# A change to a kernel

A Trainium2 kernel in raw Bass. Each change is traced through the code before it is run; then its result is given, and at the end why.

## The inputs

From the reference program:

~~~python
D_MODEL = 2048
BATCH = 1
SEQ = 256
DEPTH = 2
N_MIXERS = 2
N_RET_LAYERS = (DEPTH + 1) // 2
N_GDN_LAYERS = DEPTH // 2
N_MEM = 256
MIX_WIDTH = 2 * D_MODEL
TOK_WIDTH = 3 * MIX_WIDTH // 4
MEM_WIDTH = MIX_WIDTH - TOK_WIDTH
QK_HEAD_DIM = 128
N_QK_HEADS = TOK_WIDTH // 256
QK_WIDTH = N_QK_HEADS * QK_HEAD_DIM
RET_V_HEAD_DIM = TOK_WIDTH // N_QK_HEADS
GDN_V_HEAD_DIM = 128
N_GDN_V_HEADS = TOK_WIDTH // GDN_V_HEAD_DIM
GDN_GQA = N_GDN_V_HEADS // N_QK_HEADS
MEM_HEADS = 4
MEM_HEAD_DIM = MEM_WIDTH // MEM_HEADS
CONV_WIDTH = 4
CHUNK = 64
ROPE_BASE = 10000.0
CONV_CH = 2 * QK_WIDTH + TOK_WIDTH
RET_COLS = CONV_CH + MEM_WIDTH + MIX_WIDTH
GDN_COLS = RET_COLS + 2 * N_GDN_V_HEADS
DEEPNORM_ALPHA = (2.0 * DEPTH) ** 0.25
DEEPNORM_BETA = (8.0 * DEPTH) ** -0.25
LN_EPS = 1e-5
NORM_EPS = 1e-6
DEPTH_2 = 1
MIX_WIDTH_2 = D_MODEL
POOL_WIDTH = MIX_WIDTH_2 // 2
POOL_WINDOWS = (2, 4, 8, 16)
POOL_GROUP = POOL_WIDTH // len(POOL_WINDOWS)
HGRN_HEAD_DIM = 128
def setup_inputs(seed=0):
    out = dict(first_inputs(seed))
    for name, value in second_inputs(seed + 1).items():
        if name != "x":
            out[name + "_2"] = value
    return out
def setup_inputs(seed=0):
    import zlib
    import numpy as np
    out = dict(_drawn_inputs(seed))
    spreads = {}
    factors = {'ret_norm_g': 8.0,
     'gdn_norm_g': 21.652,
     'pool_b_2': 5.017,
     'mem': 3.738,
     'w_mem_kv': 3.703}
    for name, (base, spread) in spreads.items():
        noise = np.random.default_rng([zlib.crc32(name.encode()), seed]).standard_normal(out[name].shape)
        drawn = base * np.exp(spread * noise) if base else spread * noise
        out[name] = jnp.asarray(drawn.astype(out[name].dtype))
    for name, factor in factors.items():
        out[name] = (out[name] * factor).astype(out[name].dtype)
    return out
~~~

## The kernel

This version passes the check below. Parts that the changes do not touch are left out, as marked.

~~~python
import math
from contextlib import ExitStack
import numpy as np
import concourse.bass as bass
from concourse import mybir
P = 128
SEQ, D = 256, 2048
TT = SEQ // P
MIX = 2 * D
TOK = 3 * MIX // 4
MEMW = MIX - TOK
QKW = TOK // 2
CONV = 2 * QKW + TOK
NVH = TOK // P
COL = 512
KB = 4
# ... lines 17 to 19 left out
BR = GROUPS + MGROUPS
# ... lines 21 to 25 left out
FFG = FF // COL
LEVELS = [2 ** i for i in range(7)]
WINDOWS = (2, 4, 8, 16)
TWO_PI = 2 * math.pi
TURN_PARTS = (6.28125, 1.9350051879882812e-03, 3.0199159819567e-07)
# ... lines 31 to 37 stand in the diff
C_POOL = C_DEC + 12 * 2 * P
C_ALL = C_POOL + 4 * 3 * P
def shape_constants():
    c = np.zeros((P, C_ALL), np.float64)
    i = np.arange(P)
# ... lines 43 to 50 stand in the diff
    for h in range(12):
        lg = math.log1p(-2.0 ** (-5 - h))
        at = C_DEC + h * 2 * P
        rel = (col - row).astype(float)
        c[:, at:at + P] = np.where(rel >= 0, np.exp(lg * np.maximum(rel, 0)), 0) * QSCALE
        c[:, at + P:at + 2 * P] = np.exp(lg * (rel + P)) * QSCALE
    for n, w in enumerate(WINDOWS):
        at = C_POOL + n * 3 * P
# ... lines 59 to 64 left out
PHASES = [
# ... lines 66 to 68 left out
    ("ret", GROUPS, [["o0"], ["o1"], ["s0", "ba"], ["s1", "bb"]]),
    ("att0", MGROUPS, [["ba"], ["bb"], ["s0", "o0"], ["s1", "o1"]]),
    ("mem1", 1, turned_fills()),
    ("kv1", 1, [[], [], [], []]),
# ... lines 73 to 82 stand in the diff
    ("hgrn", 2, [
        ["qa", "fa", "d0"] + [f"l{s}" for s in LEVELS[0::2]] + ["o0"],
        ["qb", "fb", "d1"] + [f"l{s}" for s in LEVELS[1::2]] + ["o1"],
        ["x", "ba"], ["bb"]]),
# ... lines 87 to 90 left out
def fill(phase, step, g=0):
    for bank in range(4):
        before = 0
        for name, rounds, steps in PHASES:
            if name == phase and step in steps[bank]:
                return bank, g * len(steps[bank]) + (before + steps[bank].index(step) + 1)
            before += rounds * len(steps[bank])
    raise KeyError((phase, step))
# ... lines 99 to 113 left out
W_GDN = W_KV1 + 4
# ... lines 115 to 117 left out
B_L1, B_HG, B_MLP = BR, 2 * BR, 2 * BR + 4
def build(nc, x_in, mem_in, pos_in, w_ret, ret_g, w_gdn, conv_w, a_log, dt_bias, gdn_g, w_kv, w_out,
# ... lines 120 to 122 left out
    ALU, ACT, AX = mybir.AluOpType, mybir.ActivationFunctionType, mybir.AxisListType
    ds = bass.ds
    with ExitStack() as ctx:
        def sb(name, cols, dt=f32):
            return ctx.enter_context(nc.sbuf_tensor(name, [P, cols], dt))
# ... lines 128 to 139 left out
        cst = sb("cst", C_MAIN)
# ... lines 141 to 146 left out
        n0, n1 = sb("n0", 1024), sb("n1", 1024)
        zs, br = sb("zs", 1024), sb("br", 1024)
        cb = sb("cb", 4 * (SEQ + 3))
        cv, sq = sb("cv", 1024), sb("sq", 1024)
        kn, vn, st = sb("kn", COL), sb("vn", COL), sb("st", COL)
# ... lines 152 to 158 stand in the diff
            return small[:, 130 + 2 * n:132 + 2 * n]
        def level_mask(n):
            return cst[:, C_LV + n * P:C_LV + (n + 1) * P]
        accs = [psum(f"acc{p}") for p in range(2)]
# ... lines 163 to 167 left out
        sub_used = sem("sub_used")
        wide_taken = sem("wide_taken")
# ... lines 170 to 174 left out
        signals = {
# ... lines 176 to 194 left out
            "out_squares": "sums of squares of a tile's heads",
# ... lines 196 to 207 left out
            "lb_arg": "argument of the lower bound",
            "lb_ready": "the lower bound",
            "lev_arg": "log decays of a level",
            "lev_exp": "decays of a level",
            "lev_ready": "decayed q and k of a level",
# ... lines 213 to 219 stand in the diff
            "pool_hi": "high part of a pooled group",
            "pool_in": "a pooled group's operand",
            "pool_loaded": "pooling's bands and maps",
            "pool_mapped": "a pooled group",
# ... lines 224 to 244 left out
        def _(sp):
# ... lines 246 to 357 left out
        def _(pe):
# ... lines 359 to 436 left out
            def take(phase, step, g=0):
                b, n = fill(phase, step, g)
                if not (isinstance(n, int) and n == 1):
                    pe.wait_ge(emptied[b], n - 1)
                return bank[b], filled[b]
# ... lines 442 to 448 left out
            def turn_natural(phase, steps, g, src):
                for n, step in enumerate(steps):
                    turn(phase, step, g, lambda k, t: src[:, t * COL + (2 * n + k) * P:t * COL + (2 * n + k + 1) * P])
# ... lines 452 to 477 left out
            def branch(phase, g, b):
                pe.wait_ge(s["branch_ready"], b + 1)
                turn_natural(phase, ("ba", "bb"), g, br)
# ... lines 481 to 492 left out
            def ret_out(g):
                pe.wait_ge(wide_taken, 2 * (W_RET + 3 * g + 2))
# ... lines 495 to 502 left out
            def gdn_gates():
# ... lines 504 to 506 left out
                for k in range(16):
# ... lines 508 to 511 left out
                    mm = pe.matmul(dst[0:n, 0:SEQ], w_h, h, start=False, stop=k == 15)
                mm.then_inc(done, 1)
# ... lines 514 to 520 left out
            def gdn_sums():
                n = 2 * NVH
                pe.wait_ge(s["g_ready"], 1)
                for step, lhs in (("cum", tri), ("last", ones[:, :])):
                    dst, done = take("gates", step)
                    pe.matmul(dst[:, 0:n], lhs, gates[:, 0:n], start=True, stop=True).then_inc(done, 1)
                dst, done = take("gates", "turned")
# ... lines 528 to 536 stand in the diff
                    pairs(step, g, off)
                dst, done = take("gdn", "kn", g)
                for h in range(2):
                    at = COL + h * SEQ
                    tr = pe.transpose(dst[:, h * P:(h + 1) * P], cv[:, at:at + P], ident)
                tr.then_inc(done, 1)
            def pairs(step, g, off):
                dst, done = take("gdn", step, g)
                for t in range(TT):
                    for h in range(2):
                        at = h * SEQ + t * P
                        mm = pe.matmul(dst[:, (2 * t + h) * P:(2 * t + h + 1) * P], cv[:, COL + at:COL + at + P],
                                       cv[:, off + at:off + at + P], start=True, stop=True)
                mm.then_inc(done, 1)
            def gdn_queries(g):
                pe.wait_ge(s["squared"], 2 * g + 2)
                dst, done = take("gdn", "ss", g)
                for n, off in enumerate((COL, 0)):
                    for t in range(TT):
                        for h in range(2):
                            at = off + h * SEQ + t * P
# ... lines 558 to 588 stand in the diff
                    mm.then_inc(done, 1)
            def gdn_v(g):
                pe.wait_ge(wide_taken, 2 * (W_GDN + 3 * g + 2))
                turn_natural("gdn", ("va", "vb"), g, n1)
            def gdn_v_back(g, t):
                pe.wait_ge(s["silu_done"], 3 * g + 3)
# ... lines 595 to 598 left out
            def per_head(step, g, lhs, rhs):
                dst, done = take("gdn", step, g)
                for hh in range(4):
                    mm = pe.matmul(dst[:, hh * P:(hh + 1) * P], lhs(hh), rhs[:, hh * P:(hh + 1) * P], start=True, stop=True)
                mm.then_inc(done, 1)
            def gdn_run(g, n):
                if n == 0:
                    in_place("gdn", "n64_0", g)
                    per_head("vn0", g, lambda hh: head(0, ui, hh), n1[:, 0:COL])
                if n == 1:
                    pe.wait_ge(s["tail_ready"], g + 1)
                    in_place("gdn", "kn", g)
                    dst, done = take("gdn", "st", g)
                    for h in range(2):
                        mm = pe.matmul(dst[:, h * SEQ:(h + 1) * SEQ], kn[:, h * P:(h + 1) * P], xi[:, h * SEQ:(h + 1) * SEQ],
                                       start=True, stop=True)
                    mm.then_inc(done, 1)
                    in_place("gdn", "vn0", g)
                    per_head("o0", g, lambda hh: head(0, dt_, hh), vn)
                if n == 2:
                    in_place("gdn", "st", g)
                    for step, off in (("ks", COL), ("qs", 0)):
                        dst, done = take("gdn", step, g)
                        for h in range(2):
                            at = off + h * SEQ + P
                            mm = pe.matmul(dst[:, h * SEQ:(h + 1) * SEQ], cv[:, at:at + P], st[:, h * SEQ:(h + 1) * SEQ],
                                           start=True, stop=True)
                        mm.then_inc(done, 1)
                if n == 3:
                    in_place("gdn", "ks", g)
                    per_head("vn1", g, lambda hh: head(1, ui, hh), xi[:, COL:2 * COL])
                if n == 4:
                    in_place("gdn", "vn1", g)
                    per_head("o1", g, lambda hh: head(1, dt_, hh), vn)
            def att_scores(phase, g):
                pe.wait_ge(s["att_q_turned"], n_att(phase) + g + 1)
                for t in range(TT):
                    dst, done = take(phase, f"s{t}", g)
                    for h in range(2):
                        for k in range(2):
                            c = 2 * h + k
                            mm = pe.matmul(dst[:, h * SEQ:(h + 1) * SEQ], cv[:, c * SEQ + t * P:c * SEQ + (t + 1) * P],
                                           mk[:, (4 * g + c) * SEQ:(4 * g + c + 1) * SEQ], start=k == 0, stop=k == 1)
                    mm.then_inc(done, 1)
            def n_att(phase):
                return 0 if phase == "att0" else MGROUPS
            def att_out(phase, g):
                pe.wait_ge(s["att_p_turned"], n_att(phase) + g + 1)
                for t in range(TT):
                    dst, done = take(phase, f"o{t}", g)
                    for h in range(2):
                        for k in range(2):
                            at = h * COL + k * SEQ + t * P
                            v = k * 1024 + g * COL + h * SEQ
                            mm = pe.matmul(dst[:, h * SEQ:(h + 1) * SEQ], ui[:, at:at + P], mv[:, v:v + SEQ],
                                           start=k == 0, stop=k == 1)
                    mm.then_inc(done, 1)
            def layer(m, w, b0, steps, phase, att, first_steps, placing, count, last_steps=None):
# ... lines 657 to 683 left out
                    body(2 * r + 3, 1)
                m += 3 + 4 * (GROUPS - 1)
                w += 3 * GROUPS
# ... lines 687 to 696 stand in the diff
                wide(m + 1, 1, w, 4 * (b - 1), beside(1))
                wide(m + 2, 0, w + 1, 0, beside(2))
                wide(m + 3, 1, w + 2, 0, beside(3))
                tall(m + 4, b - 1, 0, w + 4, (phase, GROUPS - 1), beside(4))
                tall(m + 5, b, 0, w + 4, (att, 0), None, after_tall=True, held=8)
                tall(m + 6, b + 1, 0, w + 4, (att, 1), last_steps, after_tall=True, held=12, early=True)
            def ret_steps(g, q):
                if q == 18:
                    ret_scores(g)
# ... lines 706 to 729 stand in the diff
            def hgrn_diagonal(g):
                in_place("hgrn", "qa", g)
                in_place("hgrn", "qb", g)
                pe.wait_ge(s["ksc_ready"], g + 1)
                for t in range(TT):
                    dst, done = take("hgrn", f"d{t}", g)
                    for hh in range(4):
                        at = hh * SEQ + t * P
                        mm = pe.matmul(dst[:, hh * P:(hh + 1) * P], lw[:, at:at + P], cv[:, at:at + P], start=True, stop=True)
                    mm.then_inc(done, 1)
            def hgrn_level(g, n):
                pe.wait_ge(s["lev_ready"], 8 * g + n + 1)
                ks, qs = (xi, ui)[n % 2], dn[:, (n % 2) * COL:(n % 2 + 1) * COL]
                dst, done = take("hgrn", "x" if n == 7 else f"l{LEVELS[n]}", g)
                for hh in range(4):
                    if n == 7:
                        mm = pe.matmul(dst[:, hh * P:(hh + 1) * P], ks[:, hh * SEQ:hh * SEQ + P], qs[:, hh * P:(hh + 1) * P],
                                       start=True, stop=True)
                        continue
                    for t in range(TT):
                        at = (2 * hh + t) * 64
                        mm = pe.matmul(dst[:, at:at + 64], ks[:, hh * SEQ + t * P:hh * SEQ + (t + 1) * P], qs[:, at:at + 64],
                                       start=True, stop=True)
                mm.then_inc(done, 1)
            def hgrn_out(g):
                pe.wait_ge(wide_taken, 2 * (W_HG + 4 * g + 3))
                in_place("hgrn", "x", g)
                in_place("hgrn", "l64", g)
                for t in range(TT):
                    dst, done = take("hgrn", f"o{t}", g)
                    for hh in range(4):
                        to, at = dst[:, hh * P:(hh + 1) * P], hh * P
# ... lines 762 to 765 left out
                    mm.then_inc(done, 1)
            def pool_bands(g):
                src = (n0, n1)[g]
                pe.wait_ge(wide_taken, 2 * (W_HG + 8 + g + 1))
                pe.wait_ge(s["pool_loaded"], 32)
                for n, step in enumerate(("da", "db")):
# ... lines 772 to 779 left out
                    mm.then_inc(done, 1)
# ... lines 781 to 874 left out
        def _(act):
# ... lines 876 to 901 left out
            def wide_out(m, pair, func, dst, norm=None, taken=None):
                act.wait_ge(sub_used, 8 * m + 8)
                if taken is not None:
                    act.wait_ge(wide_taken, 2 * taken)
                for t in range(TT):
                    scale = 1.0 if norm is None else inverse_rms(norm)[:, t:t + 1]
                    act.activation(dst(t), acc[pair][t][:, :], func, scale=scale).then_inc(wide_taken, 1)
            def gate(n):
                return gates[:, n * TT * NVH:(n + 1) * TT * NVH].rearrange("p (t c) -> p t c", t=TT)
            def tiles(buf):
                return lambda t: buf[:, t * COL:(t + 1) * COL]
            def full(phase, step, g=0):
                b, n = fill(phase, step, g)
                act.wait_ge(filled[b], n)
                return bank[b], emptied[b]
            def copy_out(phase, step, g, dst, src=lambda b: b[:, :], func=ACT.Copy, **kw):
                b, done = full(phase, step, g)
                act.activation(dst, src(b), func, **kw).then_inc(done, 1)
# ... lines 920 to 988 left out
            def layer(m, w, b0, steps, phase, att, first_steps=None, after=None, last_steps=lambda q: None):
# ... lines 990 to 1028 left out
                def z_and_weights(g):
                    act.wait_ge(s["branch_ready"], b + g)
                    wide_out(m + 2 * g + 1, 1, ACT.Silu, tiles(zs), taken=wa + 2 * g + 1)
                def weights(g):
                    if g:
                        act.wait_ge(s["att_p_turned"], n_att(att) + g)
                    for t in range(TT):
                        bk, done = full(att, f"s{t}", g)
                        act.wait_ge(s["mneg"], 2 * (n_att(att) + g) + t + 1)
                        for h in range(2):
                            c = 2 * t + h
                            op = act.activation(lw[:, c * SEQ:(c + 1) * SEQ], bk[:, h * SEQ:(h + 1) * SEQ], ACT.Exp,
                                                scale=MSCALE, bias=small[:, 110 + c:111 + c],
# ... lines 1042 to 1050 stand in the diff
                        weights(1)
                    if p == 34:
                        z_and_weights(1)
                    if p == 36:
                        b_parts(att, 0, m + 4, held=8)
# ... lines 1056 to 1068 left out
            def ret_scale(g):
                def column(k):
                    return small[:, 104 + k:105 + k]
                act.activation(small[:, 104:108], cols[:, ds(4 * g + C_RG, 4)], ACT.Copy).then_inc(s["scale_ready"], 1)
# ... lines 1073 to 1107 left out
            def silu(buf, n, g):
                c = slice(n * COL, (n + 1) * COL)
                act.activation(buf[:, c], buf[:, c], ACT.Silu).then_inc(s["silu_done"], 1)
            def out_squares(g, t):
                act.wait_ge(s["gated"], 2 * g + t + 1)
                b, done = full("gdn", f"o{t}", g)
                for hh in range(4):
                    op = act.activation(sq[:, t * COL + hh * P:t * COL + (hh + 1) * P], b[:, hh * P:(hh + 1) * P], ACT.Square,
                                        accum_out=small[:, 218 + 4 * t + hh:219 + 4 * t + hh])
                op.then_inc(done, 1)
                act.drain().then_inc(s["out_squares"], 1)
            def gdn_steps(g, n, at, pair):
# ... lines 1120 to 1126 left out
                if n == (11 if is_first(g) else 4):
                    if not is_first(g):
                        act.wait_ge(s["lower_ready"], g)
                    act.wait_ge(s["rows_here"], 16 * g + 16)
                    for t in range(TT):
                        for hh in range(4):
                            c = slice(t * COL + hh * P, t * COL + (hh + 1) * P)
                            at_g = TT * NVH + t * NVH + hh
                            bias = gates[:, at_g:at_g + 1] if is_first(g) else gates[:, ds(4 * g + at_g, 1)]
# ... lines 1136 to 1151 stand in the diff
                        silu(cv, i, g)
# ... lines 1153 to 1161 stand in the diff
                if n == 18:
# ... lines 1163 to 1169 stand in the diff
                if n == 24:
                    for i, step in enumerate(("va", "vb")):
                        b, c = fill("gdn", step, g)
                        act.wait_ge(emptied[b], c)
                    act.activation(sq[:, :], sq[:, :], ACT.Silu).then_inc(s["silu_done"], 1)
                if n in (27, 29):
                    t = (n - 27) // 2
                    act.wait_ge(s["values_scaled"], g + 1)
                    b, done = full("gdn", ("va2", "vb2")[t], g)
                    for hh in range(4):
                        to = t * COL + hh * P
# ... lines 1181 to 1205 stand in the diff
            def rms_root(n):
                act.activation(small[:, 242 + 2 * n:244 + 2 * n], small[:, 148:150], ACT.Sqrt, scale=1.0 / D, bias=eps_sb[:, 1:2])\
                    .then_inc(s["rms_root"], 1)
# ... lines 1209 to 1227 left out
            def broadcast(dst, row):
                act.dma_start(dst, row.partition_broadcast(P)).then_inc(s["rows_spread"], 16)
            act.dma_start(cst[:, 0:P], consts[:, 0:P]).then_inc(s["ident_loaded"], 16)
# ... lines 1231 to 1244 left out
            def gates_loaded():
                act.dma_start(n0[:, 0:16 * n48].rearrange("p (k c) -> p k c", k=16),
                              w_gdn[0][:, CONV + MEMW + MIX:].rearrange("(k p) c -> p k c", p=P)).then_inc(s["ab_loaded"], 16)
                act.dma_start(n1[:, 0:NVH], dt_bias[0].partition_broadcast(P)).then_inc(s["ab_loaded"], 16)
                act.dma_start(n1[:, NVH:n48], a_log[0].partition_broadcast(P)).then_inc(s["ab_loaded"], 16)
            def gates_hi():
                act.wait_ge(s["ab_loaded"], 48)
                act.activation(b_hi[:, 0:16 * n48], n0[:, 0:16 * n48], ACT.Copy).then_inc(s["ab_hi"], 1)
# ... lines 1253 to 1437 left out
        def _(dve):
            tt, ts, stt = dve.tensor_tensor, dve.tensor_scalar, dve.scalar_tensor_tensor
            MUL, ADD, SUB, MAX, MIN = ALU.mult, ALU.add, ALU.subtract, ALU.max, ALU.min
            one_row = ones[:, 0:1].to_broadcast([P, SEQ])
            def full(phase, step, g=0):
                b, n = fill(phase, step, g)
                dve.wait_ge(filled[b], n)
                return bank[b], emptied[b]
# ... lines 1446 to 1492 left out
            def squares(buf, order):
                return buf.rearrange(f"p ({order} c) -> p b t c", t=TT, b=KB)
            def turn_rows(dst, src, i, cols=range(4), blocks=slice(0, KB)):
                for j in cols:
                    last = dve.transpose(squares(dst, "b t")[32 * j:32 * (j + 1), blocks, :, 32 * i:32 * (i + 1)],
                                         squares(src, "t b")[32 * i:32 * (i + 1), blocks, :, 32 * j:32 * (j + 1)])
                return last
            def turn(dst, src, between=lambda i: None):
                for i in range(4):
# ... lines 1502 to 1509 stand in the diff
                        for bk, n in ((a, na), (b, nb)):
                            if not (isinstance(n, int) and n == 1):
                                dve.wait_ge(emptied[bk], n - 1)
                    if i < 3:
                        turn_rows(dst, src, i)
                    else:
                        turn_rows(dst, src, i, range(3))
                        turn_rows(dst, src, i, (3,), slice(0, 2)).then_inc(filled[a], 1)
                        turn_rows(dst, src, i, (3,), slice(2, 4)).then_inc(filled[b], 1)
            def add(m, j, pair, dst, tiles=range(TT), early=0):
                for t in tiles:
                    if early and t == 0:
                        dve.wait_ge(s["first_tile"], early)
                    else:
                        dve.wait_ge(sub_used, 8 * m + 2 * j + 2)
                    to = dst[:, t * D + j * COL:t * D + (j + 1) * COL]
                    tt(to, acc[(pair + j) % 2][t][:, :], to, ADD).then_inc(out_added, 1)
            def by(buf, n):
                return buf.rearrange("p (n c) -> p n c", n=n)
            def spread(ap, n):
                return ap.unsqueeze(1).to_broadcast([P, n, ap.shape[1]])
            def gated(i, phase, g, w, src):
                dve.wait_ge(wide_taken, 2 * (w + 1))
                tt(br[:, :], src, zs[:, :], MUL).then_inc(s["branch_ready"], 1)
            def ret_rotate(g, at, pair, first):
                dve.wait_ge(sub_used, 8 * at + 8)
# ... lines 1536 to 1549 left out
                dve.wait_ge(wide_taken, 2 * (W_RET + 3 * g))
# ... lines 1551 to 1553 left out
                last.then_inc(wide_taken, 2)
                dve.drain()
                turn(lw, cv[:, :]).then_inc(s["qk_turned"], 1)
# ... lines 1557 to 1565 left out
            def ret_norm(g):
# ... lines 1567 to 1573 left out
                last.then_inc(s["stats"], 1)
# ... lines 1575 to 1583 left out
            def ret_end(g, i):
                dve.wait_ge(wide_taken, 2 * (W_RET + 3 * g + 3))
# ... lines 1586 to 1591 left out
                for h in range(2):
# ... lines 1593 to 1595 left out
                    tt(to, b[:, :].rearrange("p (t c) -> p t c", t=TT), z, MUL).then_inc(done, 1)
                dve.drain().then_inc(s["branch_ready"], 1)
# ... lines 1598 to 1603 left out
            def conv(dst, g, begun, tiles):
                for tap in (2, 1, 0):
                    shift = 3 - tap
                    for i, (step, first) in enumerate(tiles):
# ... lines 1608 to 1610 left out
                        for k in range(2):
                            at, tile = 64 + 8 * tap + first + k, (first + k) % 4
                            y = dst[:, tile * SEQ + shift:(tile + 1) * SEQ]
                            last = stt(out=y, in0=b[:, k * SEQ:(k + 1) * SEQ - shift], scalar=small[:, at:at + 1], in1=y,
                                       op0=MUL, op1=ADD)
                        if not tap:
                            last.then_inc(done, 1)
                    if tap:
                        dve.drain()
            def gdn_group(g):
                dve.tensor_copy(by(small[:, 0:48], 12), by(gates[:, :], 12)[:, :, ds(4 * g, 4)])
                for half in range(2):
                    taps = by(small[:, 64 + 16 * half:80 + 16 * half], 2)
                    src = by(cols[:, P * (1 + half):P * (1 + half) + 96], 2)
                    dve.tensor_copy(taps[:, :, 0:2], src[:, :, ds(2 * g, 2)])
                    dve.tensor_copy(taps[:, :, 2:4], src[:, :, ds(2 * g + 12, 2)])
                    last = dve.tensor_copy(taps[:, :, 4:8], src[:, :, ds(4 * g + 24, 4)])
                last.then_inc(s["taps_ready"], 1)
# ... lines 1629 to 1640 stand in the diff
                ts(s_eps, ss[:, 4:8], EPS / QSCALE ** 2, EPS * EPS / QSCALE ** 2, MUL, ADD).then_inc(ss_done, 1)
                dve.drain()
                def pair(ap):
# ... lines 1644 to 1652 left out
                kk, kk_done = full("gdn", "kk", g)
                for t in range(TT):
                    for hh in range(4):
                        at, n = (2 * t + hh // 2) * P, 4 * t + hh
# ... lines 1657 to 1667 stand in the diff
                        to = by(dt_[:, t * COL:(t + 1) * COL], 4).rearrange("p (h v) c -> p h v c", v=2)[:, :, v, :]
                        last = tt(to, to, by(qk[:, 2 * t * P:2 * (t + 1) * P], 2), MUL)
                last.then_inc(qk_done, 1)
# ... lines 1671 to 1683 stand in the diff
                b, _ = full("gdn", "o0", g)
                dve.wait_ge(wide_taken, 2 * (W_GDN + 3 * g + 3))
                tt(br[:, 0:COL], b[:, :], zs[:, 0:COL], MUL).then_inc(s["gated"], 1)
                b, done = full("gdn", "ks", g)
                for hh in range(4):
                    last = stt(out=per(1, xi, hh), in0=b[:, hh * P:(hh + 1) * P], scalar=s_state[:, hh:hh + 1],
                               in1=per(1, n1, hh), op0=MUL, op1=ADD)
                last.then_inc(done, 1)
            def gdn_sum(g):
                a, a_done = full("gdn", "qs", g)
                tt(by(xi[:, 0:COL], 4), by(a[:, :], 4), small[:, 28:32].unsqueeze(2).to_broadcast([P, 4, P]), MUL).then_inc(a_done, 1)
                dve.drain()
                b, _ = full("gdn", "o1", g)
                tt(b[:, :], b[:, :], xi[:, 0:COL], ADD)
                dve.drain()
                tt(br[:, COL:], b[:, :], zs[:, COL:], MUL).then_inc(s["gated"], 1)
            def gdn_out(g):
                dve.wait_ge(s["out_squares"], 2 * g + 2)
                stt(out=s_out.rearrange("p (n v) -> p n v", v=2), in0=small[:, 218:226].rearrange("p (n v) -> p n v", v=2), scalar=1.0 / P,
                    in1=s_eps.unsqueeze(2).to_broadcast([P, 4, 2]), op0=MUL, op1=ADD).then_inc(s["norms_arg"], 1)
                dve.wait_ge(s["out_root"], g + 1)
                dve.reciprocal(s_out, s_out).then_inc(s["norms_ready"], 1)
            def head_norm(src, tmp, n, between):
# ... lines 1707 to 1709 left out
                dve.tensor_reduce(small[:, 218:226], by(tmp[:, :], 8), AX.X, ADD).then_inc(s["stats"], 1)
# ... lines 1711 to 1713 left out
                dve.drain()
                tt(by(tmp[:, :], 8), by(src[:, 0:1024], 8), small[:, 234:242].unsqueeze(2).to_broadcast([P, 8, P]), MUL)
# ... lines 1716 to 1721 stand in the diff
                    b, done = full("gdn", f"p{size}_{t}", g)
                    tt(upper(by(pi[:, t * COL:(t + 1) * COL], 4)), upper(by(b[:, :], 4)), upper(spread(level_mask(n), 4)), MUL).then_inc(done, 1)
            def gdn_level_n(g, n):
# ... lines 1725 to 1730 stand in the diff
                        return b[:, at:at + 256].rearrange("p (n s) -> p n s", s=size)
                    last = tt(halves(ui, 1), halves(ui, 1), res(0), SUB)
                    if size == 32:
                        last = tt(halves(xi, 0), halves(xi, 0), res(256), SUB)
                    last.then_inc(done, 1)
                if size < 32:
                    dve.drain()
                    dve.transpose(xi[:, :], ui[:, :]).then_inc(s["turned_back"], 1)
            def gdn_scale(k):
                return cols[:, C_GG:C_GG + 1]
            def att_q(n, g, m, w):
                dve.wait_ge(sub_used, 8 * (m + 2 * g) + 8)
                dve.wait_ge(wide_taken, 2 * (w + 2 * g))
                turn(cv, accs[0][:, :]).then_inc(wide_taken, 2)
                dve.drain().then_inc(s["att_q_turned"], 1)
            def att_largest(att, g):
                for t in range(TT):
                    b, _ = full(att, f"s{t}", g)
# ... lines 1749 to 1752 left out
            def att_weights(att, g):
# ... lines 1754 to 1756 left out
                turn(ui, lw).then_inc(s["att_p_turned"], 1)
                dve.drain()
            def att_gate(att, g, w):
                dve.wait_ge(wide_taken, 2 * (w + 2 * g + 2))
                for t in range(TT):
                    b, done = full(att, f"o{t}", g)
                    for h in range(2):
                        c = 2 * t + h
                        at = slice(c * SEQ, (c + 1) * SEQ)
                        last = stt(out=br[:, at], in0=b[:, h * SEQ:(h + 1) * SEQ], scalar=small[:, 124 + c:125 + c], in1=zs[:, at],
                                   op0=MUL, op1=MUL)
                    last.then_inc(done, 1)
                dve.drain().then_inc(s["branch_ready"], 1)
# ... lines 1770 to 1773 left out
            def gdn_layer_body(g, at, pair, first=False):
                if not first:
                    gdn_sum(g - 1)
                gdn_group(g)
# ... lines 1778 to 1791 stand in the diff
                between()
            def layer(m, w, b0, body, end, att, n_att, beside=lambda j: None):
# ... lines 1794 to 1837 left out
            def layer_norm(i, part=None, after={}):
                for t in range(TT):
                    last = dve.bn_aggr(small[:, 156 + 2 * t:158 + 2 * t], small[:, 170 + 24 * t:194 + 24 * t])
                last.then_inc(s["ln_stats"], 1)
# ... lines 1842 to 2040 left out
                dve.tensor_copy(br[:, :], sq[:, :]).then_inc(s["branch_ready"], 1)
# ... lines 2042 to 2130 left out
~~~

## The check

Each version is built for the chip and then run in the instruction-level simulator with its race detector on. The run must end, and the outputs must be finite and agree with the reference within bounds. A version can fail by a data race, a semaphore race, a deadlock, NaN or inf, wrong values, a read of memory that it has not written, or a refusal by the build. The simulator fills memory that was never written with NaN and refuses most reads of bytes that still belong to an earlier tile.

## Change 1, to the kernel above

~~~diff
--- before.py
+++ after.py
@@ -31,7 +31,8 @@
 ROUND = 1.5 * 2 ** 23
 PI_BELOW = 3.1415925
 TINY = 2.0 ** -64
-C_ID, C_TRI, C_LOW, C_M1, C_LV = 0, P, 2 * P, 3 * P, 4 * P
+C_ID, C_TRI, C_SAME, C_OWN, C_LV = 0, P, 2 * P, 3 * P, 4 * P
+SQ = 8
 C_FREQ = C_LV + 7 * P
 C_MAIN = C_FREQ + 64
 C_DEC = C_MAIN
@@ -43,8 +44,9 @@
     row, col = i[:, None], i[None, :]
     c[:, C_ID:C_ID + P] = np.eye(P)
     c[:, C_TRI:C_TRI + P] = row <= col
-    c[:, C_LOW:C_LOW + P] = row > col
-    c[:, C_M1:C_M1 + P] = -((row // 2 == col // 2) & (row > col)).astype(float)
+    c[:, C_SAME:C_SAME + P] = row // SQ == col // SQ
+    c[:, C_OWN:C_OWN + P // SQ] = row // SQ == np.arange(P // SQ)[None, :]
+    c[:, C_OWN + P // SQ:C_OWN + P // SQ + SQ] = row % SQ == np.arange(SQ)[None, :]
     for n, s in enumerate(LEVELS):
         c[:, C_LV + n * P:C_LV + (n + 1) * P] = (row // (2 * s) == col // (2 * s)) & (row % (2 * s) < s) & (col % (2 * s) >= s)
     c[:, C_FREQ:C_FREQ + 64] = (10000.0 ** (-np.arange(64) / 64))[None, :]
@@ -73,10 +75,10 @@
     ("x1", 1, turned_fills()),
     ("gates", 1, [["abt", "ab"], ["cum"], ["last"], ["turned"]]),
     ("gdn", GROUPS, [
-        ["q", "qk", "p2_0", "p4_0", "va2", "p8_0", "p16_0", "p32_0", "p64_0", "vn0", "qs"],
-        ["k", "ss", "va"] + [f"n{s}_0" for s in LEVELS[1:]] + ["o0", "o1"],
-        ["kk", "p2_1", "p4_1", "p8_1", "vb2", "p16_1", "p32_1", "p64_1", "st", "vn1", "ba"],
-        ["kn", "vb"] + [f"n{s}_1" for s in LEVELS[1:]] + ["ks", "bb"],
+        ["q", "kk", "rep", "p8_0", "va2", "p16_0", "p32_0", "p64_0", "vn0", "qs"],
+        ["k", "kn", "ss", "va"] + [f"n{s}_0" for s in LEVELS[3:]] + ["o0", "o1"],
+        ["qk", "p8_1", "p16_1", "vb2", "p32_1", "p64_1", "st", "vn1", "ba"],
+        ["vb"] + [f"n{s}_1" for s in LEVELS[3:]] + ["ks", "bb"],
     ]),
     ("att1", MGROUPS, [["ba"], ["bb"], ["s0", "o0"], ["s1", "o1"]]),
     ("h2", 1, turned_fills()),
@@ -152,7 +154,9 @@
         big = sb("big", 6 * 1024)
         lnw = big[:, 0:2 * D]
         dn, dt_, lw, xi, ui, pi = (big[:, k * 1024:(k + 1) * 1024] for k in range(6))
-        ident, tri, low, negm1 = (cst[:, c:c + P] for c in (C_ID, C_TRI, C_LOW, C_M1))
+        ident, tri, same = (cst[:, c:c + P] for c in (C_ID, C_TRI, C_SAME))
+        own, place = cst[:, C_OWN:C_OWN + P // SQ], cst[:, C_OWN + P // SQ:C_OWN + P // SQ + SQ]
+        base = sb("base", 3 * 8 * SQ)
         s_inv, s_low, s_val, s_state, s_eps, s_out = (scales[:, a:b] for a, b in ((0, 4), (4, 12), (12, 20), (20, 24), (24, 28), (32, 40)))
         log_decays = nc.dram_tensor("log_decays", (TT, NVH, P), f32).ap()
         def inverse_rms(n):
@@ -213,7 +217,8 @@
             "ln_root": "standard deviations of the rows",
             "ln_stats": "variances of the rows",
             "logf_ready": "logs of the forget gates",
-            "lower_ready": "a group's lower triangles and 2 x 2 inverses",
+            "lower_ready": "a group's lower triangles and the inverses of their 8 x 8 squares",
+            "squares_placed": "a group's 8 x 8 squares, row by row",
             "mneg": "minus the largest scores",
             "ones_made": "ones and epsilons",
             "out_ready": "a finished piece of the output",
@@ -528,9 +533,6 @@
                 pe.matmul(dst[0:n, 0:P], gates[:, 0:n], tri, start=True, stop=True).then_inc(done, 1)
             def head(t, buf, hh):
                 return buf[:, t * COL + hh * P:t * COL + (hh + 1) * P]
-            def gdn_qk(g):
-                pe.wait_ge(wide_taken, 2 * (W_GDN + 3 * g + 1))
-                turn_natural("gdn", ("q", "k"), g, n0)
             def gdn_keys(g):
                 pe.wait_ge(s["silu_done"], 3 * g + 1)
                 for step, off in (("kk", COL),):
@@ -558,31 +560,46 @@
                             c = 4 * n + 2 * t + h
                             mm = pe.matmul(dst[:, c:c + 1], sq[:, at:at + P], ones[:, 0:1], start=True, stop=True)
                 mm.then_inc(done, 1)
-                pe.wait_ge(s["silu_done"], 3 * g + 2)
-                pairs("qk", g, 0)
+            def gdn_base(g):
+                pe.wait_ge(s["squares_placed"], g + 1)
+                dst, done = take("gdn", "rep", g)
+                pe.matmul(dst[:, :], same, pi[:, 0:COL], start=True, stop=True).then_inc(done, 1)
             def gdn_level_p(g, n):
                 size = LEVELS[n]
-                if n == 1:
+                if n == 3:
                     pe.wait_ge(s["lower_ready"], g + 1)
                 for t in range(TT):
-                    if n > 1:
+                    if n > 3:
                         in_place("gdn", f"n{size // 2}_{t}", g)
                     dst, done = take("gdn", f"p{size}_{t}", g)
                     for hh in range(4):
-                        mm = pe.matmul(dst[:, hh * P:(hh + 1) * P], head(t, lw, hh), head(t, ui, hh), start=True, stop=True)
+                        l, x = head(t, lw, hh), head(t, ui, hh)
+                        if size == 64 and hh:
+                            mm = pe.matmul(dst[0:64, hh * 64:(hh + 1) * 64], l[64:P, 0:64], x[64:P, 64:P], start=True, stop=True)
+                        elif size == 64:
+                            mm = pe.matmul(dst[:, 0:64], l, x[:, 64:P], start=True, stop=True)
+                        else:
+                            mm = pe.matmul(dst[:, hh * P:(hh + 1) * P], l, x, start=True, stop=True)
                     mm.then_inc(done, 1)
             def gdn_level_n(g, n):
                 size = LEVELS[n]
                 for t in range(TT):
                     in_place("gdn", f"p{size}_{t}", g)
-                    if 2 <= n <= 5:
-                        pe.wait_ge(s["turned_back"], 4 * g + n - 1)
+                    if n in (4, 5):
+                        pe.wait_ge(s["turned_back"], 2 * g + n - 3)
                     dst, done = take("gdn", f"n{size}_{t}", g)
                     def half(ap, side):
                         return ap.rearrange("p (n two s) -> p n two s", two=2, s=size)[:, :, side, :]
                     def to(at):
                         return dst[:, at:at + 64].rearrange("p (n s) -> p n s", s=size)
                     for hh in range(4):
+                        at = t * COL + hh * 64
+                        if size == 64 and hh:
+                            mm = pe.matmul(dst[0:64, hh * 64:(hh + 1) * 64], head(t, xi, hh)[0:64, 0:64], pi[0:64, at:at + 64], start=True, stop=True)
+                            continue
+                        if size == 64:
+                            mm = pe.matmul(dst[:, 0:64], head(t, xi, hh), pi[:, at:at + 64], start=True, stop=True)
+                            continue
                         mm = pe.matmul(to(hh * 64), head(t, xi, hh), half(head(t, pi, hh), 1), start=True, stop=True)
                         if size == 32:
                             mm = pe.matmul(to(256 + hh * 64), head(t, pi, hh), half(head(t, xi, hh), 0), start=True, stop=True)
@@ -687,10 +704,10 @@
                 b = b0 + GROUPS
                 def att_steps(p):
                     steps(GROUPS - 1, 32 + p)
-                    if p in (15, 29):
-                        att_scores(att, (p - 15) // 14)
-                    if p in (21, 36):
-                        att_out(att, (p - 21) // 15)
+                    if p in (17, 30):
+                        att_scores(att, (p - 17) // 13)
+                    if p in (23, 36):
+                        att_out(att, (p - 23) // 13)
                 def beside(n):
                     return lambda q: att_steps(8 * n + q)
                 wide(m, 0, w, 4 * (b - 1) - 1, beside(0))
@@ -706,24 +723,25 @@
                 if q == 21:
                     ret_out(g)
             def gdn_steps(g, q):
-                if q == 9:
-                    gdn_qk(g)
-                if q == 13:
+                if q == 14:
                     gdn_keys(g)
-                if q == 14:
+                if q == 15:
                     gdn_queries(g)
+                if q == 17:
+                    pe.wait_ge(s["silu_done"], 3 * g + 2)
+                    pairs("qk", g, 0)
                 if q == 18:
                     gdn_v(g)
-                if q in range(21, 33, 2):
-                    gdn_level_p(g, (q - 19) // 2)
-                if q in range(22, 33, 2):
-                    gdn_level_n(g, (q - 20) // 2)
+                if q == 19:
+                    gdn_base(g)
+                if q in (23, 25, 27, 29):
+                    gdn_level_p(g, 3 + (q - 23) // 2)
+                if q in (24, 26, 28, 30):
+                    gdn_level_n(g, 3 + (q - 24) // 2)
                 if q in (24, 26):
                     gdn_v_back(g, (q - 24) // 2)
-                if q in range(34, 39):
-                    gdn_run(g, q - 34)
-                if q == 44:
-                    branch("gdn", g, B_L1 + g)
+                if q in range(33, 38):
+                    gdn_run(g, q - 33)
             def hgrn_turn(g, n):
                 pe.wait_ge(wide_taken, 2 * (W_HG + 4 * g + 1 + n))
                 turn_natural("hgrn", (("qa", "qb"), ("fa", "fb"))[n], g, (n0, n1)[n])
@@ -1042,9 +1060,9 @@
                                                 accum_out=small[:, 120 + c:121 + c])
                         op.then_inc(done, 1)
                 def att_steps(p):
-                    if p < 16:
+                    if p < 24:
                         steps(GROUPS - 1, 32 + p, m - 4, 1)
-                    if p == 18:
+                    if p == 20:
                         z_and_weights(0)
                         weights(0)
                     if p == 33:
@@ -1136,16 +1154,14 @@
                             act.activation(dn[:, c], cb[:, c], ACT.Abs, scale=-1.0, bias=bias)
                     act.drain()
                     act.activation(dn[:, :], dn[:, :], ACT.Exp, scale=-1.0).then_inc(s["decay_ready"], 1)
-                if n == 10:
-                    wide_out(at, pair, ACT.Copy, tiles(n0))
-                if n == 12:
+                if n == 13:
                     act.wait_ge(s["taps_ready"], g + 1)
                     if not is_first(g):
                         b, c = fill("gdn", "qs", g - 1)
                         act.wait_ge(filled[b], c)
                     first_tap(cv, 2, "k", g).then_inc(s["conv_begun"], 1)
                     first_tap(cv, 0, "q", g).then_inc(s["conv_begun"], 1)
-                if n == 14:
+                if n == 15:
                     for i, step in ((1, "k"), (0, "q")):
                         b, c = fill("gdn", step, g)
                         act.wait_ge(emptied[b], c)
@@ -1153,9 +1169,9 @@
                         act.wait_ge(s["silu_done"], 3 * g + 2 - i)
                         c = slice(i * COL, (i + 1) * COL)
                         act.activation(sq[:, c], cv[:, c], ACT.Square).then_inc(s["squared"], 1)
-                if n == 16:
+                if n == 17:
                     copy_out("gdn", "kn", g, kn[:, 0:2 * P], lambda b: b[:, 0:2 * P])
-                if n == 17:
+                if n == 18:
                     b, c = fill("gdn", "ss", g)
                     act.wait_ge(filled[b], c)
                     act.activation(s_inv, bank[b][:, 0:4], ACT.Sqrt, bias=eps_sb[:, 1:2]).then_inc(s["key_root"], 1)
@@ -1163,7 +1179,7 @@
                     if not is_first(g):
                         b, c = fill("gdn", "o1", g - 1)
                         act.wait_ge(filled[b], c)
-                    wide_out(at + 1, 1 - pair, ACT.Copy, tiles(n1))
+                    wide_out(at + 1, 1 - pair, ACT.Copy, tiles(n1), taken=W_GDN + 3 * g + 1)
                 if n == 21:
                     first_tap(sq, 4, "va", g).then_inc(s["conv_begun"], 1)
                     first_tap(sq, 6, "vb", g).then_inc(s["conv_begun"], 1)
@@ -1181,25 +1197,25 @@
                         op = act.activation(n1[:, to:to + P], b[:, hh * P:(hh + 1) * P], ACT.Copy,
                                             scale=s_val[:, 4 * t + hh:4 * t + hh + 1])
                     op.then_inc(done, 1)
+                if n == 36:
+                    copy_out("gdn", "vn0", g, vn[:, :])
                 if n == 37:
-                    copy_out("gdn", "vn0", g, vn[:, :])
-                if n == 38:
                     copy_out("gdn", "st", g, st[:, :])
                     out_squares(g, 0)
+                if n == 39:
+                    copy_out("gdn", "vn1", g, vn[:, :])
                 if n == 40:
-                    copy_out("gdn", "vn1", g, vn[:, :])
+                    out_squares(g, 1)
                 if n == 41:
-                    out_squares(g, 1)
-                if n == 42:
                     act.wait_ge(s["norms_arg"], g + 1)
                     act.activation(s_out, s_out, ACT.Sqrt).then_inc(s["out_root"], 1)
-                if n == 43:
+                if n == 42:
                     act.wait_ge(s["norms_ready"], g + 1)
                     for k in range(8):
                         c = slice(k * P, (k + 1) * P)
                         op = act.activation(br[:, c], br[:, c], ACT.Copy, scale=s_out[:, k:k + 1])
                     op.then_inc(s["branch_ready"], 1)
-                if n == 47:
+                if n == 50:
                     b_parts("gdn", g, at + (3 if is_first(g) else 4), gdn_scale)
             def gdn_scale(k):
                 return cols[:, C_GG:C_GG + 1]
@@ -1502,8 +1518,8 @@
                     last = turn_rows(dst, src, i)
                     between(i)
                 return last
-            def turn_out(phase, g, src, rows=range(4)):
-                (a, na), (b, nb) = fill(phase, "ba", g), fill(phase, "bb", g)
+            def turn_out(phase, g, src, rows=range(4), steps=("ba", "bb")):
+                (a, na), (b, nb) = (fill(phase, step, g) for step in steps)
                 dst = banks[a // 2][:, :]
                 for i in rows:
                     if i == 0:
@@ -1629,12 +1645,9 @@
             def gdn_decay(g):
                 dve.wait_ge(s["decay_ready"], g + 1)
                 tt(by(dt_[:, :], 8), by(dn[:, :], 8), spread(tri, 8), MUL)
-            def odd(buf):
-                return buf.rearrange("p n (c two) -> p n c two", two=2)[:, :, :, 1]
-            def even(buf):
-                return buf.rearrange("p n (c two) -> p n c two", two=2)[:, :, :, 0]
+            near, inv, tmp = (base[:, k * 8 * SQ:(k + 1) * 8 * SQ] for k in range(3))
+            own_square = own.unsqueeze(1).unsqueeze(3).to_broadcast([P, 8, P // SQ, SQ])
             def gdn_lower(g):
-                dve.tensor_copy(odd(by(xi[:, :], 8)), odd(spread(ident, 8)))
                 ss, ss_done = full("gdn", "ss", g)
                 dve.wait_ge(s["key_root"], g + 1)
                 dve.reciprocal(s_inv, s_inv)
@@ -1657,11 +1670,30 @@
                         last = stt(out=per(t, lw, hh), in0=kk[:, at:at + P], scalar=s_low[:, n:n + 1], in1=per(t, dn, hh), op0=MUL, op1=MUL)
                 last.then_inc(kk_done, 1)
                 dve.drain()
-                tt(even(by(xi[:, :], 8)), even(by(lw[:, :], 8)), even(spread(negm1, 8)), MUL)
-                dve.drain()
-                tt(even(by(xi[:, :], 8)), even(by(xi[:, :], 8)), even(spread(ident, 8)), ADD)
-                dve.drain()
-                dve.transpose(ui[:, :], xi[:, :]).then_inc(s["lower_ready"], 1)
+                wide = by(pi[:, :], 8).rearrange("p m (b j) -> p m b j", j=SQ)
+                tt(wide, by(lw[:, :], 8).rearrange("p m (b j) -> p m b j", j=SQ), own_square, MUL)
+                dve.drain()
+                dve.tensor_reduce(by(near[:, :], 8), by(pi[:, :], 8).rearrange("p m (b j) -> p m j b", j=SQ), AX.X, ADD)
+                dve.drain()
+                tt(pi[:, 0:COL].rearrange("p (m j i) -> p m j i", j=SQ, i=SQ), by(near[:, :], 8).unsqueeze(3).to_broadcast([P, 8, SQ, SQ]),
+                   place.unsqueeze(1).unsqueeze(1).to_broadcast([P, 8, SQ, SQ]), MUL).then_inc(s["squares_placed"], 1)
+            def gdn_base(g):
+                rows = by(inv[:, :], 8)
+                dve.tensor_copy(rows, spread(place, 8))
+                dve.drain()
+                b, done = full("gdn", "rep", g)
+                low = b[:, :].rearrange("p (m j i) -> p m j i", j=SQ, i=SQ)
+                for j in range(SQ - 1):
+                    n = SQ - 1 - j
+                    prod = by(tmp[:, 0:8 * n], 8)
+                    last = tt(prod, low[:, :, j, j + 1:], rows[:, :, j:j + 1].to_broadcast([P, 8, n]), MUL)
+                    dve.drain()
+                    tt(rows[:, :, j + 1:], rows[:, :, j + 1:], prod, SUB)
+                    dve.drain()
+                last.then_inc(done, 1)
+                tt(by(ui[:, :], 8).rearrange("p m (b i) -> p m b i", i=SQ), rows.unsqueeze(2).to_broadcast([P, 8, P // SQ, SQ]), own_square, MUL)
+                dve.drain()
+                dve.transpose(xi[:, :], ui[:, :]).then_inc(s["lower_ready"], 1)
                 qk, qk_done = full("gdn", "qk", g)
                 for t in range(TT):
                     for v in range(2):
@@ -1671,13 +1703,13 @@
             def gdn_mid(g, adds):
                 gdn_lower(g)
                 conv(sq, g, 4 * g + 3, (("va", 4), ("vb", 6)))
-                for n in range(1, 7):
+                gdn_base(g)
+                for n in range(3, 7):
                     gdn_level_p(g, n)
-                    if n == 6:
-                        adds(3)
                     gdn_level_n(g, n)
-                    if 3 <= n <= 5:
-                        adds(n - 3)
+                    if n >= 4:
+                        adds(n - 4)
+                adds(3)
                 copied("gdn", "vn0", g)
                 b, _ = full("gdn", "vn0", g)
                 tt(by(xi[:, 0:COL], 4), by(b[:, :], 4), small[:, 32:36].unsqueeze(2).to_broadcast([P, 4, P]), MUL).then_inc(s["tail_ready"], 1)
@@ -1716,6 +1748,11 @@
                 dve.drain()
             def gdn_level_p(g, n):
                 size = LEVELS[n]
+                if size == 64:
+                    for t in range(TT):
+                        b, done = full("gdn", f"p{size}_{t}", g)
+                        dve.tensor_copy(pi[0:64, t * COL:t * COL + 256], b[0:64, 0:256]).then_inc(done, 1)
+                    return
                 def upper(ap):
                     return ap if size == 32 else ap.rearrange("p h (n two s) -> p h n two s", two=2, s=size)[:, :, :, 1, :]
                 for t in range(TT):
@@ -1725,6 +1762,10 @@
                 size = LEVELS[n]
                 for t in range(TT):
                     b, done = full("gdn", f"n{size}_{t}", g)
+                    if size == 64:
+                        to = by(ui[0:64, t * COL:(t + 1) * COL], 4)[:, :, 64:P]
+                        tt(to, to, by(b[0:64, 0:256], 4), SUB).then_inc(done, 1)
+                        continue
                     def halves(buf, side):
                         return buf[:, t * COL:(t + 1) * COL].rearrange("p (n two s) -> p n two s", two=2, s=size)[:, :, side, :]
                     def res(at):
@@ -1778,14 +1819,23 @@
                 gdn_decay(g)
                 if not first:
                     gdn_out(g - 1)
+                dve.wait_ge(sub_used, 8 * at + 8)
+                dve.wait_ge(wide_taken, 2 * (W_GDN + 3 * g))
+                turn_out("gdn", g, accs[pair], steps=("q", "k"))
+                dve.drain().then_inc(wide_taken, 2)
                 conv(cv, g, 4 * g + 1, (("k", 2), ("q", 0)))
                 if not first:
+                    gdn_turn(g - 1)
                     b_parts("gdn", g - 1, B_L1 + g - 1, gdn_scale)
                 gdn_mid(g, (lambda j: None) if first else (lambda j: add(at + 3, j, 1 - pair, x_sb)))
+            def gdn_turn(g):
+                dve.wait_ge(s["branch_ready"], B_L1 + g + 1)
+                turn_out("gdn", g, br)
             def gdn_end(g, i, between):
                 gdn_sum(g)
                 gdn_out(g)
                 between()
+                gdn_turn(g)
                 b_parts("gdn", g, i, gdn_scale)
             def ret_last(g, i, between):
                 ret_end(g, i)
~~~

### Trace

1. The hunks, in order.
 - Constants: C_LOW and C_M1 become C_SAME and C_OWN, with SQ = 8.
 - PHASES "gdn": new bank lists; sizes 2 and 4 are gone and "rep" is new.
 - New SBUF tensor `base`, 3*8*8 = 192 columns; new signal `squares_placed`.
 - PE: `gdn_qk` removed, `gdn_base` added, size-64 matmuls narrowed, `turned_back` recounted, step numbers moved, `branch("gdn")` removed.
 - ACT: the n0 copy is removed, steps are moved, and the n1 `wide_out` gains `taken`.
 - DVE: `turn_out` takes steps; `gdn_lower` is split, with a new `gdn_base`; size-64 evacuations narrowed; q/k and ba/bb are turned by DVE.

2. Constants. C_OWN holds 16 columns of row//8 == c, then 8 columns of row%8 == i, inside a 128-column block. `own` is [P,16] and `place` is [P,8]. Both lie in `cst`, below C_MAIN. Do they reach every reader? The constants come from the same array, and the old C_LOW and C_M1 lay in the same columns. Closed by position.

3. Fill order per bank. Bank 0 is q, kk, rep, p8_0, va2, p16_0, p32_0, p64_0, vn0, qs: 10 fills. Bank 1 is k, kn, ss, va, n8_0, n16_0, n32_0, n64_0, o0, o1: 10. Bank 2 is qk, p8_1, p16_1, vb2, p32_1, p64_1, st, vn1, ba: 9. Bank 3 is vb, n8_1, n16_1, n32_1, n64_1, ks, bb: 7. LEVELS[3:] is 8, 16, 32, 64, which matches.

4. `turn_out` uses `dst = banks[a // 2][:, :]` over a bank pair. For q and k, a=0 and b=1, so `banks[0]` is banks 0 and 1. For ba and bb, a=2 and b=3, so `banks[1]`. Both pairs are adjacent. The first half of the blocks signals filled[a]. DVE writes fp32, which PSUM takes from VectorE.
 `turn_out` reads accs[pair] straight from PSUM. `ret_rotate` and `att_q` work from accs too (`turn(cv, accs[0][:, :])`), so the operand form is legal; here source and destination both lie in PSUM, one tensor input.
 Layout: q and k as turned hold b=0..3 and t=0,1, block b at b*256+t*128. The old `turn_natural` gave step n, k, t the same columns. Bank 0 gets blocks 0 and 1 (512 columns), which is "q"; bank 1 gets "k". Same.

5. Waits of the q/k turn. `turn_out` waits emptied[bk] >= n-1 at i == 0. q of group g waits for qs of g-1, emptied in `gdn_sum(g-1)` on DVE, earlier in the body. k waits for o1 of g-1. Who empties it? ACT `out_squares(g-1,1)` at n = 40. In the body `gdn_out(g-1)` waits `out_squares` 2g+2 before the q/k turn, so that is satisfied. For the other direction, ACT n=40 needs `gated` from `gdn_sum`, which DVE performs first. ACT's n=41 and n=42 for g-1 come as steps 32+p, before n=13 of g at p=13. `gdn_turn(g-1)` waits `branch_ready`, which n=42 (p=10) gives. Closed.

6. `wide_taken`. The q/k acc was taken by ACT with two increments; now DVE increments 2 on the drain after waiting 2*(W_GDN+3g). Then the n1 `wide_out` waits 2*(W_GDN+3g+1), which is exactly that count. Does an increment on `dve.drain()` follow the completed reads? The Trainium skill's PSUM page says a drain waits for the engine to go fully idle. Ordering closed. The zs copy follows it on ACT.

7. Is there a cycle at ACT n=18? ACT waits `wide_taken` from DVE's q/k turn. DVE's turn needs only `sub_used` and earlier results. ACT n=13 waits `taps_ready`, given in `gdn_group`. ACT's `first_tap` for "k" and "q" reads the fills that DVE made. The DVE conv then waits `conv_begun` on hidden lines. Closed.

8. PE program order: q 14 kk+kn, 15 ss, 17 qk, 18 va/vb, 19 rep, 23 p8, 24 n8 and va2, 25 p16, 26 n16 and vb2, 27 p32, 28 n32, 29 p64, 30 n64, 33 vn0, 34 st and o0, 35 ks/qs, 36 vn1, 37 o1.
 Bank 0: kk, rep, p8_0, va2 (24), p16_0: matches. Bank 1: kn, ss, va, n8_0 and on: matches. Bank 2: qk, p8_1, p16_1 (25), vb2 (26), p32_1 (27): matches. Bank 3: vb, n8_1 and on: matches.
 Is qk at 17 able to wait on the previous ba's emptying? qk is fill 9g+1, so it needs ba of g-1 emptied by `b_parts` on ACT at n=50, which is 32+18 = ACT step p=18, plus DVE's share. ACT p=18 also holds n=18. PE at 17 blocks until then. ACT n=18 of the new group needs "ss" filled (PE 15) and `sub_used` for at+1. That second wide product is run by PE around q=8..15 and its last pieces end at the tile boundary, before 17. Whether n=50 precedes or follows n=18 inside ACT p=18, both need only PE work through step 16. Closed.

9. rep. `gdn_base` on DVE follows conv(sq), which waits for va and vb (PE 18) and ACT n=21 `first_tap`. PE 19 waits `squares_placed`, given at the end of `gdn_lower`, before the conv. PE 19 needs kk emptied, done in `gdn_lower`. No loop.
 `gdn_lower` needs `key_root` from ACT n=18, which needs ss at PE 15. At the first group ACT n=11 `decay_ready` comes earlier. Closed.

10. SBUF hazards of pi. `squares_placed` comes from the write to pi[:,0:512], after a drain following the reduce that read pi. PE reads pi, and DVE next writes pi in level p8, after full p8, itself later on PE than rep. The reduce reads the view "p m j b", innermost b with stride 8, so the sum is over blocks: near[p,m,j]. Only the own block is nonzero. Closed. The `pi[:,0:COL]` view is 8*8*8 = 512. `same` (row//8 equal) is symmetric, so out[p,(m,j,i)] = sum over q in p's square of near[q,m,j]*place[q,i] = L[square row i, col j].

11. Substitution. With rows[p,m,i], row p holding c = p%8, it forms x[i] -= L[i,j]*x[j] for i > j, started from e_c. That yields inv[i,c] at row c, the transposed inverse. `ui` is set to rows placed in the own block, ui[c,i] = inv[i,c]. Previously `xi` held the inverse and ui = transpose(xi). `dve.transpose` works in 32x32 blocks; an 8-square fits inside. xi = transpose(ui) holds the inverse. Is the diagonal or upper part of lw used? Only low[:,j,j+1:]. Closed.
 In the slice `low[:, :, j, j+1:]`, shape is [P,8,n]; prod is [P,8,n] over tmp[0:8n]. The next trip overwrites tmp after a drain. `last.then_inc(done,1)` is attached after later instructions were issued: `last` is the seventh product, which has read low, yet its increment is set on that instruction itself. It is the last bank read. Closed.

12. AP widths: `own_square` is [P,8,16,8], four dims with the partition. The `near` and `place` broadcast operands also have four dims. `own.unsqueeze(1).unsqueeze(3)` has steps 0,1,0. Three free dims are within the ISA headers' 4-D tensor layout. "(m j i)" with `place` steps 0,0,1 is equal in shape. tensor_tensor takes bank rep as its only PSUM input. Starts are at partition 0. Closed.

13. Size 64. For hh=0 the full matmul writes dst[:,0:64] over all 128 partitions; hh>=1 writes rows 0:64 from l[64:P,0:64] and x[64:P,64:P], K at partitions 64-127, output at 0. Masked rows 0:64 of L^T x: product p[i,c] = sum_k l[k,i] x[k,c]. For i<64 and c>=64, is x[k,c] for k<64 zero? ui is block diagonal at 64 by then, so zero. Equal.
 The row tile changes between hh=0 (rows 0-127) and hh>=1 (rows 64-127), all into one bank. The PSUM page warns only of different row tiles concurrently on one bank; hh>=1 share a tile, and hh=0 spans the whole array, so rows 64-127 conflict and it is not independent.
 n64 at hh>=1 uses xi[0:64,0:64] and pi[0:64], row tile at 0. All alike within the bank. For p64 the evacuation reads b[0:64,0:256] unmasked into pi[0:64, t*COL..+256]. Does hh=0 of n64 read `pi[:, at:at+64]` over 128 rows? Rows 64:P there hold old p32 data, finite, against xi[64:P, :]. The output used is rows 0:64 with weight xi[k, 0:64] for k>=64. xi's lower-left 64 is zero, because the 64 level has not been applied. Closed at finite times zero.

14. pi at p64 for t=0 overwrites columns 0:256 while PE's n32 reads of pi may run. DVE waits full p64_0, which PE issues after n32_0 and n32_1, and the skill says MATMULs complete in program order. Closed.

15. `turned_back`. DVE increments for size < 32, n=3 and 4: two per group. PE n=4 waits 2g+1 and n=5 waits 2g+2. Closed. For n=5 the drain is skipped and n=6 reads xi's lower halves as before.
 Final ui at 64: only rows 0:64, columns 64:P are updated. Result `b[0:64,0:256]` is by 4 of 64 columns. Matches.

16. n0 was filled by ACT and read by `gdn_qk`; both gone. The gates' use of n0 and n1 at the start has own waits, but n1's `wide_out` now meets DVE reads of `dt_bias` in n1, earlier. Formerly n1 was written at the same step. Closed as unchanged.

17. `gdn_turn` before `b_parts`: ba is fill 9(g+1) and needs vn1 emptied by ACT n=39; bb needs ks emptied by DVE. At the body, `gdn_turn(g-1)` writes bank 2 by DVE before PE's qk. PE's qk waits emptied of ba. Does DVE's `sub_used` count and PE's attention use in the last group fit? "att1" ba is next on bank 0 (after qs). att_scores at p=17 takes s0 in bank 2, waiting for gdn ba emptied: ACT `b_parts` at n=50, p=18, then DVE's. ACT p=20 handles the scores. PE's tall products for b-1 start in m+4 at p=32. ACT p=18 needs `gdn_turn` by DVE in `gdn_end`, after branch_ready at p=10. `between` is hidden; it stood there before. `if p < 24` reaches n=55, covering 50. Closed.

18. Forecast. Storage grows by 768 bytes a partition; no total can be formed. The riskiest new access is DVE turning accs into banks 0 and 1; `sub_used` and the emptied waits in `turn_out` close it, and the drain publishes the release. The hidden `between` and b_parts lines leave residual doubt. No printed line yields a fault, so a pass is forecast.

Verdict before the run: it passes the check (chance of passing: 70 in 100).

### Result

The version passed the check. It also gave the right result on a Trainium2 chip.

## Why change 1 passed

A near version deadlocked:

~~~text
DeadlockException: Deadlock detected!
simulate(): machine quiescent with 45 timeline(s) still parked — deadlock:
  core 0 I-1229: parked on SemWait { wait: SyncWait { sync_type: semaphore, id: 104, ant_name: Some("hi_ready"), wait_mode: sem_ge_reg, wait_value: None, wait_reg: Some("Pool_tmp_1226") }, receive_overhead_ns: 35 }
  core 0 I-13119: parked on SemWait { wait: SyncWait { sync_type: semaphore, id: 112, ant_name: Some("filled3"), wait_mode: sem_ge_imm, wait_value: Some(34), wait_reg: None }, receive_overhead_ns: 8 }
[cut]
~~~

From that version to this one (the hunks that bear on the fault; 4 others are left out):

~~~diff
--- before.py
+++ after.py
@@ -76,8 +76,8 @@
     ("gates", 1, [["abt", "ab"], ["cum"], ["last"], ["turned"]]),
     ("gdn", GROUPS, [
-        ["q", "qk", "p8_0", "va2", "p16_0", "p32_0", "p64_0", "vn0", "qs"],
-        ["k", "ss", "va"] + [f"n{s}_0" for s in LEVELS[3:]] + ["o0", "o1"],
-        ["kk", "rep", "p8_1", "p16_1", "vb2", "p32_1", "p64_1", "st", "vn1", "ba"],
-        ["kn", "vb"] + [f"n{s}_1" for s in LEVELS[3:]] + ["ks", "bb"],
+        ["q", "kk", "rep", "p8_0", "va2", "p16_0", "p32_0", "p64_0", "vn0", "qs"],
+        ["k", "kn", "ss", "va"] + [f"n{s}_0" for s in LEVELS[3:]] + ["o0", "o1"],
+        ["qk", "p8_1", "p16_1", "vb2", "p32_1", "p64_1", "st", "vn1", "ba"],
+        ["vb"] + [f"n{s}_1" for s in LEVELS[3:]] + ["ks", "bb"],
     ]),
     ("att1", MGROUPS, [["ba"], ["bb"], ["s0", "o0"], ["s1", "o1"]]),
@@ -561,6 +561,4 @@
                             mm = pe.matmul(dst[:, c:c + 1], sq[:, at:at + P], ones[:, 0:1], start=True, stop=True)
                 mm.then_inc(done, 1)
-                pe.wait_ge(s["silu_done"], 3 * g + 2)
-                pairs("qk", g, 0)
             def gdn_base(g):
                 pe.wait_ge(s["squares_placed"], g + 1)
@@ -725,4 +728,7 @@
                 if q == 15:
                     gdn_queries(g)
+                if q == 17:
+                    pe.wait_ge(s["silu_done"], 3 * g + 2)
+                    pairs("qk", g, 0)
                 if q == 18:
                     gdn_v(g)
~~~

The easiest break is a cycle through bank 2. Its `ba` of group g-1 is emptied with `b_parts`: ACT's share at `n == 50`, which falls at step 18 of group g, then DVE's. So PE may wait on that emptying only if ACT needs nothing later from PE before it.

This version's line `["qk", "p8_1", "p16_1", "vb2", "p32_1", "p64_1", "st", "vn1", "ba"]` puts `qk` behind `ba`. `pairs("qk", g, 0)` is issued at `q == 17`, after `kk`, `kn` and `ss`, and ACT does not read `qk`.

The near version had `kk` first in bank 2. `gdn_keys` at step 14 therefore stopped on the old `ba` before issuing `kn` in bank 3. ACT at `n == 17` waits for `kn` before reaching `n == 50`, so neither moves. The parked wait on `filled3` at 34 fits likely `kn` of group 1. The phases whose bank 3 lists are printed give 12 + 4 + 1 = 17 earlier fills, so the left-out phases and those built by `turned_fills()`, whose body is left out, must give 8; the message does not name the fill. The `hi_ready` wait is likely downstream.

The rule is from the code: `take` waits `emptied[b]` at `n - 1`, and each engine runs its stream in order.

The trace in hindsight. The forecast was right. Step 8 decided it, with steps 3 and 5: it placed `kk` and `kn` on banks 0 and 1 and tested the `qk` wait against `n == 50`.

Step 5 is false in "waits `out_squares` 2g+2": `gdn_out(g-1)` waits 2(g-1)+2 = 2g. The order it concludes still holds.

Step 13's claim that the matmuls of `hh=0` and `hh>=1` are "not independent" was a guess. Steps 7, 16 and 17 leaned on left-out lines (`conv`'s wait, n1's early readers, `between`, `b_parts`). The passing run settles those doubts for the simulator, and the correct chip result supports them there.

To carry over. When fills move between PSUM banks, find who empties the preceding fill of that bank, and check that before that emptying neither the emptying engine nor an engine it waits for waits for anything the blocked engine issues later.
